# Four hybrid layers: FFN, gated recurrence, mLSTM or windowed attention, per-layer embedding

A Trainium2 kernel in Tile, and a series of changes to it. Each change is traced through the code, then its result is given.

The residual stream stays transposed in four SBUF tiles `h`, and each of four layers runs an FFN, one mixer chosen by `layer % 3`, a second FFN and a gated embedding step. `unit` streams weights through three `wraw` buffers, two units per DMA from the sync queue; ScalarE writes `wh`, gain-scaled where a gain is passed, and VectorE the remainder `wl`, as `split` does for the activations `xh` and `xl`. `gemm_cols` and `gemm_rows` accumulate on TensorE into PSUM banks from a seven-slot pool, `gemm_cols` with two 256-column groups per bank. VectorE and ScalarE evacuate the banks, apply the norm factor and nonlinearity, and `push` prepares the next operands. The waits for data between engines follow from the recorded accesses to tiles; the code places no semaphore by hand.

## The inputs

The reference program's inputs, by name, type and shape:

~~~text
x: float32 [1, 256, 1024]
p: float32 [4, 1, 256, 256]
norm_gains: float32 [4, 4, 1024]
w_ffn_gu: float32 [4, 2, 1024, 5632]
w_ffn_down: float32 [4, 2, 2816, 1024]
w_ple_gate: float32 [4, 1024, 1024]
w_ple_proj: float32 [4, 256, 1024]
hg_lower_bounds: float32 [4, 1024]
hg_w_in: float32 [2, 1024, 4096]
hg_g_norm: float32 [2, 128]
hg_w_out: float32 [2, 1024, 1024]
ml_w_qkvo: float32 [1, 1024, 3072]
ml_w_if: float32 [1, 1024, 8]
ml_b_if: float32 [1, 8]
ml_norm: float32 [1, 1024]
ml_w_out: float32 [1, 1024, 1024]
sw_w_qkv: float32 [1, 1024, 1536]
sw_q_norm: float32 [1, 64]
sw_k_norm: float32 [1, 64]
sw_sinks: float32 [1, 16]
sw_w_o: float32 [1, 1024, 1024]
~~~

## The kernel

This version passes the check below.

~~~python
from contextlib import ExitStack
import numpy as np
import concourse.bass as bass
import concourse.tile as tile
from concourse import mybir
from concourse.masks import make_identity
F32 = mybir.dt.float32
F32R = mybir.dt.float32
I32 = mybir.dt.int32
AF = mybir.ActivationFunctionType
ALU = mybir.AluOpType
AX = mybir.AxisListType
PSUM = bass.MemoryType.PSUM
P = 128
D = 1024
T = 256
NT = T // P
KT = D // P
DEPTH = 4
FF = 2816
FT = FF // P
PLE = 256
EPS = 1e-6
U = 1024
NEG = -1.0e30
HG_H = 8
ML_H, ML_DV = 4, 256
ML_CAP = 15.0
SW_H, SW_G, SW_D = 16, 4, 64
N_GAIN = 4
def kinds():
    return [layer % 3 for layer in range(DEPTH)]
def weight_plan():
    plan = []
    def gu(l, f):
        for j in range(0, FT, 4):
            n = min(4, FT - j)
            c0, w = j * P, n * P
            cols = [(c0, w), (FF + c0, w)]
            if n == 4:
                for k in range(KT):
                    plan.append([("w_ffn_gu", (l, f), k, cols)])
            else:
                for k in range(0, KT, 2):
                    plan.append([("w_ffn_gu", (l, f), k, cols), ("w_ffn_gu", (l, f), k + 1, cols)])
    def halves(name, idx, nk):
        for hf in range(2):
            for k in range(0, nk, 2):
                plan.append([(name, idx, k, [(hf * 512, 512)]), (name, idx, k + 1, [(hf * 512, 512)])])
    def ffn(l, f):
        gu(l, f)
        halves("w_ffn_down", (l, f), FT)
    for l, kind in enumerate(kinds()):
        j = (l // 3,)
        ffn(l, 0)
        if kind == 0:
            for hg in range(2):
                for k in range(KT):
                    plan.append([("hg_w_in", j, k, [(D + hg * 512, 512), (hg * 512, 512)])])
            for c in (2 * D, 3 * D):
                for k in range(KT):
                    plan.append([("hg_w_in", j, k, [(c, U)])])
            halves("hg_w_out", j, KT)
        elif kind == 1:
            for c in (0, D, 2 * D):
                for k in range(KT):
                    plan.append([("ml_w_qkvo", j, k, [(c, U)])])
            halves("ml_w_out", j, KT)
        else:
            for k in range(0, KT, 2):
                plan.append([("sw_w_qkv", j, k, [(D, 512)]), ("sw_w_qkv", j, k + 1, [(D, 512)])])
            for k in range(KT):
                plan.append([("sw_w_qkv", j, k, [(0, U)])])
            halves("sw_w_o", j, KT)
        ffn(l, 1)
        for k in range(PLE // P):
            plan.append([("w_ple_proj", (l,), k, [(0, U)])])
        halves("w_ple_gate", (l,), KT)
    return plan
class Kern:
    def __init__(self, ctx, tc, a):
        self.tc, self.nc, self.a = tc, tc.nc, a
        pool = lambda name, bufs=1, **kw: ctx.enter_context(tc.tile_pool(name=name, bufs=bufs, **kw))
        self.const = pool("const")
        self.wraw = pool("wraw", 3)
        self.wh = pool("wh", 5)
        self.wl = pool("wl", 5)
        self.xs = pool("xs")
        self.act = pool("act")
        self.tmp = pool("tmp")
        self.acc = pool("acc", 7, space=PSUM)
        self.mis = pool("mis", 1, space=PSUM)
        self.n_unit = 0
        self.raw = None
        self.n_name = 0
    def nm(self, s):
        self.n_name += 1
        return f"{s}_{self.n_name}"
    def slab(self, dtype=F32, w=1024):
        return self.act.tile([P, w], dtype, tag="slab", name=self.nm("slab"), bufs=16)
    def small(self, shape, tag, bufs=2, dtype=F32):
        return self.tmp.tile(shape, dtype, tag=tag, name=self.nm(tag), bufs=bufs)
    def s512(self, name):
        return self.tmp.tile([P, 512], F32, tag="s512", name=self.nm(name), bufs=6)
    def bank(self):
        return self.acc.tile([P, 512], F32, tag="acc", name=self.nm("acc"))
    def misc(self):
        return self.mis.tile([P, 512], F32, tag="mis", name=self.nm("mis"))
    def unit(self, scales=None):
        nc = self.nc
        n = self.n_unit
        self.n_unit += 1
        if n % 2 == 0:
            self.raw = self.wraw.tile([P, 2, U], F32, tag="wraw", name=self.nm("wraw"))
            nc.sync.dma_start(out=self.raw, in_=self.a["w_all"][n // 2].rearrange("p (u c) -> p u c", u=2))
        raw = self.raw[:, n % 2, :]
        wh = self.wh.tile([P, U], F32R, tag="wh", name=self.nm("wh"))
        wl = self.wl.tile([P, U], F32R, tag="wl", name=self.nm("wl"))
        if scales is None:
            nc.scalar.copy(out=wh, in_=raw)
            nc.vector.tensor_tensor(out=wl, in0=raw, in1=wh.bitcast(F32), op=ALU.subtract)
        else:
            w = U // len(scales)
            for i, s in enumerate(scales):
                c = slice(i * w, (i + 1) * w)
                nc.scalar.activation(wh[:, c], raw[:, c], AF.Copy, scale=s)
                nc.vector.scalar_tensor_tensor(
                    out=wl[:, c], in0=raw[:, c], scalar=s, in1=wh[:, c].bitcast(F32),
                    op0=ALU.mult, op1=ALU.subtract,
                )
        return wh, wl
    def split(self, hi, lo, src):
        self.nc.scalar.copy(out=hi, in_=src)
        self.nc.vector.tensor_tensor(out=lo, in0=src, in1=hi.bitcast(F32), op=ALU.subtract)
    def mm_w(self, ps, w, c, x, first, last, opens):
        (wh, wl), (xh, xl) = w, x
        mm = self.nc.tensor.matmul
        cs = slice(c, c + P)
        mm(ps, wh[:, cs], xh, start=first and opens, stop=last, skip_group_check=True)
    def mm_x(self, ps, w, c, x, t, first, last):
        (wh, wl), (xh, xl) = w, x
        mm = self.nc.tensor.matmul
        cs, ts = slice(c, c + 512), slice(t * P, (t + 1) * P)
        mm(ps, xh[:, ts], wh[:, cs], start=first, stop=last)
    def gemm_cols(self, x, gain, ncol=U):
        nk = len(x)
        banks = [self.bank() for _ in range(ncol // 256)]
        per = U // ncol
        for k0 in range(0, nk, per):
            w = self.unit(None if gain is None else [gain[:, k0 + i:k0 + i + 1] for i in range(per)])
            for i in range(per):
                k = k0 + i
                for c in range(ncol // P):
                    self.mm_w(banks[c // 2][:, (c % 2) * T:(c % 2 + 1) * T], w, i * ncol + c * P, x[k],
                              k == 0, k == nk - 1, c % 2 == 0)
        return banks
    def gemm_rows(self, x, gain, ncol=U):
        nk = len(x)
        nn = ncol // 512
        banks = [[self.bank() for _ in range(nn)] for _ in range(NT)]
        per = U // ncol
        for k0 in range(0, nk, per):
            w = self.unit([gain[:, k0 + i:k0 + i + 1] for i in range(per)])
            for i in range(per):
                k = k0 + i
                for t in range(NT):
                    for n in range(nn):
                        self.mm_x(banks[t][n], w, i * ncol + n * 512, x[k], t, k == 0, k == nk - 1)
        return banks
    def setup(self):
        nc, c, a = self.nc, self.const, self.a
        self.h = [c.tile([P, 512], F32, tag=f"h{j}", name=f"h{j}") for j in range(4)]
        for j in range(4):
            nc.scalar.dma_start(out=self.h[j].rearrange("p (k t) -> p k t", k=2), in_=a["xT"][j])
        self.gains = c.tile([P, DEPTH * N_GAIN * KT], F32, name="gains")
        nc.scalar.dma_start(out=self.gains, in_=a["gains"])
        ncol = a["cols"].shape[1]
        self.cols = c.tile([P, ncol], F32, name="cols")
        nc.scalar.dma_start(out=self.cols, in_=a["cols"])
        self.ident = c.tile([P, P], F32, name="ident")
        make_identity(nc, self.ident)
        self.ones = c.tile([P, 1], F32, name="ones")
        nc.gpsimd.memset(self.ones, 1.0)
        self.mhalf = c.tile([P, 16], F32, name="mhalf")
        nc.gpsimd.memset(self.mhalf, -0.5)
    def gain(self, l, i):
        o = (l * N_GAIN + i) * KT
        return self.gains[:, o:o + KT]
    def start_norm(self):
        self.x = [None] * KT
        self.ss = self.small([P, T], "ss", 2)
        self.n_ss = 0
    def push(self, j):
        nc = self.nc
        xh = self.xs.tile([P, 512], F32R, tag="xh", name=self.nm("xh"), bufs=6)
        xl = self.xs.tile([P, 512], F32R, tag="xl", name=self.nm("xl"), bufs=6)
        self.split(xh, xl, self.h[j])
        for i in range(2):
            s = slice(i * T, (i + 1) * T)
            self.x[2 * j + i] = (xh[:, s], xl[:, s])
        sq = self.s512("sq")
        nc.scalar.activation(sq, self.h[j], AF.Square)
        if self.n_ss == 0:
            nc.vector.tensor_tensor(out=self.ss, in0=sq[:, :T], in1=sq[:, T:], op=ALU.add)
        else:
            for i in range(2):
                nc.vector.tensor_tensor(out=self.ss, in0=self.ss, in1=sq[:, i * T:(i + 1) * T], op=ALU.add)
        self.n_ss += 1
    def rsqrt_mean(self, out, src, n, w):
        nc = self.nc
        nc.vector.tensor_scalar(out=out, in0=src, scalar1=1.0 / n, scalar2=EPS, op0=ALU.mult, op1=ALU.add)
        nc.gpsimd.tensor_tensor(out=out, in0=out, in1=self.mhalf[:, :w], op=ALU.pow)
    def end_norm(self):
        nc = self.nc
        ps = self.misc()
        for t in range(NT):
            nc.tensor.matmul(ps[:, t:t + 1], self.ss[:, t * P:(t + 1) * P], self.ones, start=True, stop=True)
        rc = self.small([P, NT], "rc", 2)
        self.rsqrt_mean(rc, ps[:, :NT], D, NT)
        pb = self.misc()
        for t in range(NT):
            nc.tensor.matmul(pb[:, t * P:(t + 1) * P], rc[:, t:t + 1].broadcast_to([P, P]), self.ident,
                             start=True, stop=True)
        rb = self.small([P, T], "rb", 2)
        nc.scalar.copy(out=rb, in_=pb[:, :T])
        return self.x, rc, rb
    @staticmethod
    def two(ap):
        return ap.rearrange("p (k t) -> p k t", k=2)
    @staticmethod
    def bc(rb, n=2):
        return rb.rearrange("p (o t) -> p o t", o=1).broadcast_to([P, n, T])
    def ffn(self, l, f):
        nc = self.nc
        x, rc, rb = self.end_norm()
        gain = self.gain(l, 2 * f)
        aT = []
        for j in range(0, FT, 4):
            n = min(4, FT - j)
            banks = self.gemm_cols(x, gain, 2 * n * P)
            ah, al = self.slab(F32R), self.slab(F32R)
            for i in range(n // 2):
                g, u = banks[i], banks[n // 2 + i]
                gs = self.s512("gs")
                nc.vector.tensor_tensor(out=self.two(gs), in0=self.two(g), in1=self.bc(rb), op=ALU.mult)
                nc.scalar.activation(gs, gs, AF.Silu)
                nc.vector.tensor_tensor(out=gs, in0=gs, in1=u, op=ALU.mult)
                s = slice(i * 512, (i + 1) * 512)
                self.split(ah[:, s], al[:, s], gs)
            for i in range(n):
                s = slice(i * T, (i + 1) * T)
                aT.append((ah[:, s], al[:, s]))
        self.start_norm()
        for hf in range(2):
            banks = self.gemm_cols(aT, None, 512)
            for i, b in enumerate(banks):
                j = 2 * hf + i
                y = self.s512("y")
                nc.vector.tensor_tensor(out=self.two(y), in0=self.two(b), in1=self.bc(rb), op=ALU.mult)
                nc.vector.scalar_tensor_tensor(out=self.h[j], in0=y, scalar=0.5, in1=self.h[j],
                                               op0=ALU.mult, op1=ALU.add)
                self.push(j)
    def out_proj(self, oT, gain):
        nc = self.nc
        self.start_norm()
        for hf in range(2):
            banks = self.gemm_cols(oT, gain, 512)
            for i, b in enumerate(banks):
                j = 2 * hf + i
                nc.vector.tensor_tensor(out=self.h[j], in0=b, in1=self.h[j], op=ALU.add)
                self.push(j)
    def ple(self, l):
        nc = self.nc
        x, rc, rb = self.end_norm()
        pt = self.small([P, 512], "pt", 1)
        nc.scalar.dma_start(out=pt, in_=self.a["pT"][:, l * 512:(l + 1) * 512])
        ph = self.xs.tile([P, 512], F32R, tag="ph", name=self.nm("ph"), bufs=1)
        pl = self.xs.tile([P, 512], F32R, tag="pl", name=self.nm("pl"), bufs=1)
        self.split(ph, pl, pt)
        pk = [(ph[:, k * T:(k + 1) * T], pl[:, k * T:(k + 1) * T]) for k in range(2)]
        banks = self.gemm_cols(pk, None, U)
        pw = []
        for i, b in enumerate(banks):
            if i % 2 == 0:
                sl = self.slab()
            w = sl[:, (i % 2) * 512:(i % 2 + 1) * 512]
            nc.scalar.copy(out=w, in_=b)
            pw.append(w)
        last = l == DEPTH - 1
        self.start_norm()
        for hf in range(2):
            banks = self.gemm_cols(x, self.gain(l, 3), 512)
            for i, b in enumerate(banks):
                j = 2 * hf + i
                gs = self.s512("gs")
                nc.vector.tensor_tensor(out=self.two(gs), in0=self.two(b), in1=self.bc(rb), op=ALU.mult)
                nc.scalar.activation(gs, gs, AF.Sigmoid)
                nc.vector.tensor_tensor(out=gs, in0=gs, in1=pw[j], op=ALU.mult)
                nc.vector.tensor_tensor(out=self.h[j], in0=gs, in1=self.h[j], op=ALU.add)
                if last:
                    nc.sync.dma_start(out=self.a["out"][j], in_=self.two(self.h[j]))
                else:
                    self.push(j)
    def gate_out(self, o, ss, gate, t, heads, hd, oh, ol, base):
        nc = self.nc
        ro = self.small([P, 16], "ro", 2)[:, :heads]
        self.rsqrt_mean(ro, ss, hd, heads)
        w = heads * hd
        nc.vector.tensor_tensor(out=o, in0=o, in1=gate, op=ALU.mult)
        o3 = o.rearrange("p (h d) -> p h d", d=hd)
        nc.vector.tensor_tensor(out=o3, in0=o3,
                                in1=ro.rearrange("p (h o) -> p h o", o=1).broadcast_to([P, heads, hd]), op=ALU.mult)
        ps = self.bank()
        for i in range(w // P):
            nc.tensor.transpose(ps[:, i * P:(i + 1) * P], o[:, i * P:(i + 1) * P], self.ident)
        n = w // P
        p3 = ps[:, :w].rearrange("p (k t) -> p k t", t=P)
        hi = oh.rearrange("p (k t) -> p k t", t=T)[:, base:base + n, t * P:(t + 1) * P]
        lo = ol.rearrange("p (k t) -> p k t", t=T)[:, base:base + n, t * P:(t + 1) * P]
        self.split(hi, lo, p3)
    def hg_setup(self):
        nc, c = self.nc, self.const
        o = self.col_of["lb"]
        raw = self.cols[:, o:o + HG_H * DEPTH].rearrange("p (h l) -> p h l", l=DEPTH)
        mx = c.tile([P, HG_H], F32, name="lb_mx")
        nc.vector.tensor_reduce(out=mx, in_=raw, op=ALU.max, axis=AX.X)
        e = c.tile([P, HG_H, DEPTH], F32, name="lb_e")
        b3 = lambda x: x.rearrange("p (h o) -> p h o", o=1).broadcast_to([P, HG_H, DEPTH])
        nc.vector.tensor_tensor(out=e, in0=raw, in1=b3(mx), op=ALU.subtract)
        nc.scalar.activation(e, e, AF.Exp)
        sm = c.tile([P, HG_H], F32, name="lb_sm")
        nc.vector.tensor_reduce(out=sm, in_=e, op=ALU.add, axis=AX.X)
        nc.vector.reciprocal(out=sm, in_=sm)
        nc.vector.tensor_tensor(out=e, in0=e, in1=b3(sm), op=ALU.mult)
        cum = c.tile([P, HG_H, DEPTH], F32, name="lb_cum")
        nc.vector.tensor_copy(out=cum[:, :, 0:1], in_=e[:, :, 0:1])
        for l in range(1, DEPTH):
            nc.vector.tensor_tensor(out=cum[:, :, l:l + 1], in0=cum[:, :, l - 1:l], in1=e[:, :, l:l + 1], op=ALU.add)
        self.lb = c.tile([P, DEPTH, HG_H], F32, name="lb")
        self.omlb = c.tile([P, DEPTH, HG_H], F32, name="omlb")
        for l in range(DEPTH):
            nc.vector.tensor_tensor(out=self.lb[:, l, :].rearrange("p (h o) -> p h o", o=1),
                                    in0=cum[:, :, l:l + 1], in1=e[:, :, 0:1], op=ALU.subtract)
        nc.vector.tensor_scalar(out=self.omlb, in0=self.lb, scalar1=-1.0, scalar2=1.0, op0=ALU.mult, op1=ALU.add)
        self.masks = []
        m = 1
        while m < P:
            f = c.tile([P, P], F32, name=f"maskf{m}")
            nc.gpsimd.memset(f, 1.0)
            nb = P // (2 * m)
            v = f.rearrange("p (b h i) -> p b h i", h=2, i=m)
            nc.gpsimd.memset(v[:, :, 0, :], 0.0)
            fb = f.rearrange("p (b i) -> p b i", i=2 * m)
            nc.gpsimd.affine_select(out=fb, in_=fb, pattern=[[-2 * m, nb], [0, 2 * m]], base=0, channel_multiplier=1,
                                    compare_op=ALU.is_ge, fill=0.0)
            nc.gpsimd.affine_select(out=fb, in_=fb, pattern=[[2 * m, nb], [0, 2 * m]], base=m, channel_multiplier=-1,
                                    compare_op=ALU.is_gt, fill=0.0)
            self.masks.append(f)
            m *= 2
    def hgrn(self, l):
        nc = self.nc
        x, rc, rb = self.end_norm()
        gain = self.gain(l, 1)
        A = [self.slab() for _ in range(3)]
        parts = []
        for hg in range(2):
            banks = self.gemm_cols(x, gain, U)
            g, k, q, qr = [self.slab() for _ in range(4)]
            for i in range(2):
                s = slice(i * 512, (i + 1) * 512)
                nc.vector.tensor_tensor(out=self.two(qr[:, s]), in0=self.two(banks[i]), in1=self.bc(rb), op=ALU.mult)
            nc.scalar.activation(g, qr, AF.Sigmoid)
            nc.scalar.activation(k, qr, AF.Sigmoid, scale=-1.0)
            for i in range(4):
                s, hh = slice(i * T, (i + 1) * T), hg * 4 + i
                om = self.omlb[:, l, hh:hh + 1]
                nc.vector.tensor_scalar(out=g[:, s], in0=g[:, s], scalar1=om, scalar2=self.lb[:, l, hh:hh + 1],
                                        op0=ALU.mult, op1=ALU.add)
                nc.vector.tensor_scalar(out=k[:, s], in0=k[:, s], scalar1=om, scalar2=None, op0=ALU.mult)
            for i in range(2):
                s = slice(i * 512, (i + 1) * 512)
                nc.vector.tensor_tensor(out=self.two(q[:, s]), in0=self.two(banks[2 + i]), in1=self.bc(rb), op=ALU.mult)
            nc.scalar.activation(qr, q, AF.Sigmoid)
            nc.vector.tensor_tensor(out=q, in0=q, in1=qr, op=ALU.mult)
            nc.vector.tensor_tensor(out=qr, in0=q, in1=g, op=ALU.mult)
            parts.append((g, k, q, qr))
        def level(hg, ks, qs, mask, into):
            for t in range(NT):
                ps = self.bank()
                for i in range(4):
                    c = slice(i * T + t * P, i * T + (t + 1) * P)
                    nc.tensor.matmul(ps[:, i * P:(i + 1) * P], ks[:, c], qs[:, c], start=True, stop=True)
                dst = A[t].rearrange("p (h t) -> p h t", t=P)[:, hg * 4:hg * 4 + 4, :]
                src = ps.rearrange("p (h t) -> p h t", t=P)
                mb = mask.rearrange("p (o t) -> p o t", o=1).broadcast_to([P, 4, P])
                if into:
                    nc.vector.copy_predicated(dst, mb.bitcast(I32), src)
                else:
                    nc.vector.tensor_tensor(out=dst, in0=src, in1=mb, op=ALU.mult)
        def levels(hg):
            g, k, q, qr = parts[hg]
            level(hg, k, q, self.ident, False)
            tot, m = g, 1
            while True:
                if m < P:
                    level(hg, k, qr, self.masks[m.bit_length() - 1], True)
                else:
                    ps = self.bank()
                    for i in range(4):
                        c0 = i * T
                        nc.tensor.matmul(ps[:, i * P:(i + 1) * P], k[:, c0:c0 + P], qr[:, c0 + P:c0 + 2 * P],
                                         start=True, stop=True)
                    nc.scalar.copy(out=A[2][:, hg * 512:(hg + 1) * 512], in_=ps)
                    return
                nb = 1024 // (2 * m)
                t3 = tot.rearrange("p (b h) -> p b h", h=2)
                for arr, half in ((qr, 1), (k, 0)):
                    v = arr.rearrange("p (b h i) -> p b h i", h=2, i=m)[:, :, half, :]
                    nc.vector.tensor_tensor(out=v, in0=v, in1=t3[:, :, 1 - half:2 - half].broadcast_to([P, nb, m]),
                                            op=ALU.mult)
                if m < P // 2:
                    new = self.s512("tot")[:, :nb]
                    nc.vector.tensor_tensor(out=new.rearrange("p (b o) -> p b o", o=1), in0=t3[:, :, 0:1],
                                            in1=t3[:, :, 1:2], op=ALU.mult)
                    tot = new
                m *= 2
        levels(0)
        banks = self.gemm_rows(x, gain)
        v = []
        for t in range(NT):
            s = self.slab()
            for n in range(2):
                nc.scalar.activation(s[:, n * 512:(n + 1) * 512], banks[t][n], AF.Copy, scale=rc[:, t:t + 1])
            v.append(s)
        levels(1)
        banks = self.gemm_rows(x, gain)
        gate = []
        for t in range(NT):
            s = self.slab()
            for n in range(2):
                c = slice(n * 512, (n + 1) * 512)
                nc.scalar.activation(s[:, c], banks[t][n], AF.Sigmoid, scale=rc[:, t:t + 1])
                nc.vector.scalar_tensor_tensor(out=s[:, c], in0=banks[t][n], scalar=rc[:, t:t + 1], in1=s[:, c],
                                               op0=ALU.mult, op1=ALU.mult)
            gate.append(s)
        oT = []
        for hg in range(2):
            oh, ol = self.slab(F32R), self.slab(F32R)
            for t in range(NT):
                ps = self.bank()
                for i in range(4):
                    hh = hg * 4 + i
                    c = slice(hh * P, (hh + 1) * P)
                    out = ps[:, i * P:(i + 1) * P]
                    if t == 0:
                        nc.tensor.matmul(out, A[0][:, c], v[0][:, c], start=True, stop=True)
                    else:
                        nc.tensor.matmul(out, A[2][:, c], v[0][:, c], start=True, stop=False)
                        nc.tensor.matmul(out, A[1][:, c], v[1][:, c], start=False, stop=True)
                o = self.s512("o")
                nc.scalar.copy(out=o, in_=ps)
                sq = self.s512("sq")
                nc.scalar.activation(sq, ps, AF.Square)
                ss = self.small([P, 16], "oss", 2)[:, :4]
                nc.vector.tensor_reduce(out=ss, in_=sq.rearrange("p (h d) -> p h d", d=P), op=ALU.add, axis=AX.X)
                self.gate_out(o, ss, gate[t][:, hg * 512:(hg + 1) * 512], t, 4, P, oh, ol, 0)
            for i in range(4):
                s = slice(i * T, (i + 1) * T)
                oT.append((oh[:, s], ol[:, s]))
        gn = self.cols[:, self.col_of["hg_g_norm"] + l // 3:][:, :1]
        self.out_proj(oT, gn.broadcast_to([P, KT]))
    def ml_setup(self):
        nc, c = self.nc, self.const
        self.tri = c.tile([P, T], F32, name="tri")
        nc.gpsimd.memset(self.tri, 0.0)
        nc.gpsimd.affine_select(out=self.tri[:, :P], in_=self.tri[:, :P], pattern=[[1, P]], base=0,
                                channel_multiplier=-1, compare_op=ALU.is_ge, fill=NEG)
        self.sel = c.tile([4, 4, P], F32, name="sel")
        nc.gpsimd.memset(self.sel, 1.0)
        nc.gpsimd.affine_select(out=self.sel, in_=self.sel, pattern=[[-1, 4], [0, P]], base=0, channel_multiplier=1,
                                compare_op=ALU.is_equal, fill=0.0)
        self.zrow = c.tile([4, T], F32, name="zrow")
        nc.gpsimd.memset(self.zrow, 0.0)
    def mlstm(self, l):
        nc = self.nc
        j = l // 3
        x, rc, rb = self.end_norm()
        gain = self.gain(l, 1)
        wraw = self.small([P, KT * 8], "wif", 1)
        nc.scalar.dma_start(out=wraw, in_=self.a["w_if"][j])
        wf, wh, wl = self.slab(), self.slab(F32R), self.slab(F32R)
        nc.vector.memset(wf, 0.0)
        for k in range(KT):
            dst = wf[:, k * P:k * P + 64].rearrange("p (a b) -> p a b", b=32)[:, :, 0:4]
            src = wraw[:, k * 8:(k + 1) * 8].rearrange("p (a b) -> p a b", b=4)
            nc.vector.tensor_scalar(out=dst, in0=src, scalar1=gain[:, k:k + 1], scalar2=None, op0=ALU.mult)
        self.split(wh, wl, wf)
        pg = self.misc()
        for k in range(KT):
            self.mm_w(pg[:, :T], (wh, wl), k * P, x[k], k == 0, k == KT - 1, True)
        z = self.slab()[:36, :T]
        nc.vector.memset(z, 0.0)
        bcol = self.cols[:, self.col_of["b_if"] + j:][:, :1]
        b15 = self.small([P, 1], "b15", 1)
        nc.vector.tensor_scalar(out=b15, in0=bcol, scalar1=1.0 / ML_CAP, scalar2=None, op0=ALU.mult)
        for r in (0, 32):
            rs = slice(r, r + 4)
            nc.vector.tensor_tensor(out=z[rs], in0=pg[rs, :T], in1=rb[rs], op=ALU.mult)
            nc.scalar.activation(z[rs], z[rs], AF.Tanh, scale=1.0 / ML_CAP, bias=b15[rs])
        rows = [self.slab() for _ in range(3)]
        ig, sp, lf, b, m, r = (rows[i // 4][0:4, (i % 4) * T:(i % 4 + 1) * T] for i in range(6))
        nc.vector.tensor_scalar(out=ig, in0=z[0:4], scalar1=ML_CAP, scalar2=None, op0=ALU.mult)
        nc.scalar.activation(sp, z[32:36], AF.Exp, scale=-ML_CAP)
        nc.scalar.activation(sp, sp, AF.Ln, bias=1.0)
        nc.vector.tensor_scalar(out=lf, in0=sp, scalar1=-1.0, scalar2=None, op0=ALU.mult)
        for t in range(NT):
            ts = slice(t * P, (t + 1) * P)
            nc.vector.tensor_tensor_scan(b[:, ts], lf[:, ts], self.zrow[:, ts], 0.0, ALU.add, ALU.add)
        nc.vector.tensor_tensor_scan(m, lf, ig, 0.0, ALU.add, ALU.max)
        nc.vector.tensor_tensor(out=r, in0=b, in1=m, op=ALU.subtract)
        cr = rows[2][0:4, :5 * P]
        nc.vector.tensor_tensor(out=cr[:, 0:T], in0=ig, in1=b, op=ALU.subtract)
        nc.vector.tensor_scalar(out=cr[:, T:T + P], in0=cr[:, 0:P], scalar1=b[:, P - 1:P], scalar2=None, op0=ALU.add)
        nc.scalar.activation(cr[:, T + P:], m, AF.Exp, scale=-1.0)
        pc = self.misc()
        for i in range(5):
            nc.tensor.transpose(pc[:, i * 4:(i + 1) * 4], cr[:, i * P:(i + 1) * P], self.ident[:4, :4])
        cc = self.small([P, 20], "ccol", 1)
        nc.vector.tensor_copy(out=cc, in_=pc[:, :20])
        E0, E1 = self.slab(), self.slab()
        for hp in range(2):
            pr = self.misc()
            for i in range(2):
                nc.tensor.matmul(pr[:, i * T:(i + 1) * T], self.sel[:, 2 * hp + i, :], r, start=True, stop=True)
            for i in range(2):
                hh = 2 * hp + i
                e0 = E0[:, hh * T:(hh + 1) * T]
                e1 = E1[:, hh * P:(hh + 1) * P]
                nc.vector.tensor_tensor(out=e0, in0=pr[:, i * T:(i + 1) * T], in1=self.tri, op=ALU.add)
                nc.vector.tensor_tensor(out=e1, in0=pr[:, i * T + P:(i + 1) * T], in1=self.tri[:, :P], op=ALU.add)
                nc.scalar.activation(e0[:, :P], e0[:, :P], AF.Exp, bias=cc[:, hh:hh + 1])
                nc.scalar.activation(e0[:, P:], e0[:, P:], AF.Exp, bias=cc[:, 8 + hh:9 + hh])
                nc.scalar.activation(e1, e1, AF.Exp, bias=cc[:, 4 + hh:5 + hh])
        banks = self.gemm_cols(x, gain, U)
        q, k = self.slab(), self.slab()
        for i in range(2):
            s = slice(i * 512, (i + 1) * 512)
            nc.vector.tensor_tensor(out=self.two(q[:, s]), in0=self.two(banks[i]), in1=self.bc(rb), op=ALU.mult)
            nc.vector.scalar_tensor_tensor(out=self.two(k[:, s]), in0=self.two(banks[2 + i]), scalar=float(P) ** -0.5,
                                           in1=self.bc(rb), op0=ALU.mult, op1=ALU.mult)
        for hp in range(2):
            ps = self.bank()
            for i in range(2):
                c = (2 * hp + i) * T
                nc.tensor.matmul(ps[:, i * T:(i + 1) * T], k[:, c:c + P], q[:, c:c + T], start=True, stop=True)
            s = slice(hp * 512, (hp + 1) * 512)
            nc.vector.tensor_tensor(out=E0[:, s], in0=E0[:, s], in1=ps, op=ALU.mult)
        ps = self.bank()
        for hh in range(4):
            c = hh * T + P
            nc.tensor.matmul(ps[:, hh * P:(hh + 1) * P], k[:, c:c + P], q[:, c:c + P], start=True, stop=True)
        nc.vector.tensor_tensor(out=E1[:, :512], in0=E1[:, :512], in1=ps, op=ALU.mult)
        banks = self.gemm_rows(x, gain)
        va = []
        W = ML_DV + 1
        for t in range(NT):
            s = self.act.tile([P, ML_H, W], F32, tag="va", name=self.nm("va"), bufs=2)
            nc.vector.memset(s[:, :, ML_DV:W], 1.0)
            for n in range(2):
                nc.scalar.activation(s[:, 2 * n:2 * n + 2, :ML_DV],
                                     banks[t][n].rearrange("p (h d) -> p h d", d=ML_DV), AF.Copy, scale=rc[:, t:t + 1])
            va.append(s)
        hout = [self.slab() for _ in range(NT)]
        hss = [self.small([P, 16], "oss", 2) for _ in range(NT)]
        for t in range(NT):
            for hh in range(ML_H):
                ps = self.bank()
                out = ps[:, :W]
                c = hh * T + t * P
                nc.tensor.matmul(out, E0[:, c:c + P], va[0][:, hh, :], start=True, stop=t == 0)
                if t == 1:
                    nc.tensor.matmul(out, E1[:, hh * P:(hh + 1) * P], va[1][:, hh, :], start=False, stop=True)
                den = self.small([P, 1], "den", 3)
                dcol = self.small([P, 1], "dcol", 3)
                nc.vector.tensor_copy(out=dcol, in_=ps[:, ML_DV:W])
                nc.vector.scalar_tensor_tensor(out=den, in0=dcol, scalar=-1.0, in1=dcol,
                                               op0=ALU.mult, op1=ALU.max)
                e = 12 + 4 * t + hh
                nc.vector.tensor_tensor(out=den, in0=den, in1=cc[:, e:e + 1], op=ALU.max)
                nc.vector.reciprocal(out=den, in_=den)
                o = hout[t][:, hh * ML_DV:(hh + 1) * ML_DV]
                nc.scalar.activation(o, ps[:, :ML_DV], AF.Copy, scale=den)
                sq = self.s512("sq")
                nc.scalar.activation(sq[:, :ML_DV], o, AF.Square, accum_out=hss[t][:, hh:hh + 1])
        banks = self.gemm_rows(x, gain)
        gate = []
        for t in range(NT):
            s = self.slab()
            for n in range(2):
                nc.scalar.activation(s[:, n * 512:(n + 1) * 512], banks[t][n], AF.Sigmoid, scale=rc[:, t:t + 1])
            gate.append(s)
        oT = []
        for g in range(2):
            oh, ol = self.slab(F32R), self.slab(F32R)
            for t in range(NT):
                s = slice(g * 512, (g + 1) * 512)
                self.gate_out(hout[t][:, s], hss[t][:, 2 * g:2 * g + 2], gate[t][:, s], t, 2, ML_DV, oh, ol, 0)
            for i in range(4):
                s = slice(i * T, (i + 1) * T)
                oT.append((oh[:, s], ol[:, s]))
        o = self.col_of["ml_norm"] + j * KT
        self.out_proj(oT, self.cols[:, o:o + KT])
    def sw_setup(self):
        nc, c = self.nc, self.const
        iot = c.tile([P, T], I32, name="iot")
        nc.gpsimd.iota(iot, pattern=[[1, T]], base=-P, channel_multiplier=-1)
        self.nd = c.tile([P, T], F32, name="nd")
        nc.vector.tensor_copy(out=self.nd, in_=iot)
        nc.gpsimd.affine_select(out=self.nd, in_=self.nd, pattern=[[-1, T]], base=P, channel_multiplier=1,
                                compare_op=ALU.is_ge, fill=NEG)
        nc.gpsimd.affine_select(out=self.nd, in_=self.nd, pattern=[[1, T]], base=0, channel_multiplier=-1,
                                compare_op=ALU.is_gt, fill=NEG)
        self.sinks = c.tile([P, SW_H], F32, name="sinks")
        self.qg = c.tile([P, 1], F32, name="qg")
    def head_norm(self, src, n):
        nc = self.nc
        w = n * SW_D
        sq = self.slab()[:, :w]
        nc.scalar.activation(sq, src, AF.Square)
        ss = self.small([P, 16], "oss", 2)[:, :n]
        nc.vector.tensor_reduce(out=ss, in_=sq.rearrange("p (h d) -> p h d", d=SW_D), op=ALU.add, axis=AX.X)
        ro = self.small([P, 16], "ro", 2)[:, :n]
        self.rsqrt_mean(ro, ss, SW_D, n)
        s3 = src.rearrange("p (h d) -> p h d", d=SW_D)
        nc.vector.tensor_tensor(out=s3, in0=s3, in1=ro.rearrange("p (h o) -> p h o", o=1).broadcast_to([P, n, SW_D]),
                                op=ALU.mult)
    def swa(self, l):
        nc = self.nc
        j = l // 3
        x, rc, rb = self.end_norm()
        gain = self.gain(l, 1)
        nc.scalar.dma_start(out=self.sinks, in_=self.a["sinks"][j:j + 1, :].broadcast_to([P, SW_H]))
        o = self.col_of["sw_q_norm"] + j
        nc.vector.tensor_scalar(out=self.qg, in0=self.cols[:, o:o + 1], scalar1=SW_D ** -0.5, scalar2=None,
                                op0=ALU.mult)
        kg = self.cols[:, self.col_of["sw_k_norm"] + j:][:, :1]
        banks = self.gemm_rows(x, gain, 512)
        kT = self.slab()
        v = []
        for t in range(NT):
            kn = self.small([P, 256], "s256", 4)
            nc.scalar.activation(kn, banks[t][0][:, :256], AF.Copy, scale=rc[:, t:t + 1])
            vv = self.small([P, 256], "s256", 4)
            nc.scalar.activation(vv, banks[t][0][:, 256:], AF.Copy, scale=rc[:, t:t + 1])
            v.append(vv)
            self.head_norm(kn, SW_G)
            kd = self.s512("kd")
            nc.vector.tensor_copy(
                out=kd.rearrange("p (g c d) -> p g c d", g=SW_G, c=2),
                in_=kn.rearrange("p (g o d) -> p g o d", g=SW_G, o=1).broadcast_to([P, SW_G, 2, SW_D]))
            ps = self.bank()
            for g in range(SW_G):
                nc.tensor.transpose(ps[:, g * P:(g + 1) * P], kd[:, g * P:(g + 1) * P], self.ident)
            nc.scalar.activation(kT.rearrange("p (g t) -> p g t", t=T)[:, :, t * P:(t + 1) * P],
                                 ps.rearrange("p (g t) -> p g t", t=P), AF.Copy, scale=kg)
        banks = self.gemm_rows(x, gain)
        qT = [self.slab() for _ in range(NT)]
        for t in range(NT):
            qn = self.slab()
            for n in range(2):
                nc.scalar.activation(qn[:, n * 512:(n + 1) * 512], banks[t][n], AF.Copy, scale=rc[:, t:t + 1])
            self.head_norm(qn, SW_H)
            for n in range(2):
                ps = self.bank()
                for i in range(4):
                    c = (4 * n + i) * P
                    nc.tensor.transpose(ps[:, i * P:(i + 1) * P], qn[:, c:c + P], self.ident)
                nc.scalar.activation(qT[t][:, n * 512:(n + 1) * 512], ps, AF.Copy, scale=self.qg)
        oH = [self.slab(F32R) for _ in range(2)]
        oL = [self.slab(F32R) for _ in range(2)]
        for g in range(SW_G):
            po = self.bank()
            for t in range(NT):
                nk = P * (t + 1)
                s = self.slab()
                for i in range(4):
                    hh = 4 * g + i
                    r = slice(SW_D * (hh % 2), SW_D * (hh % 2) + SW_D)
                    if i % (4 // (t + 1)) == 0:
                        ps = self.bank()
                    c = (i % (4 // (t + 1))) * nk
                    nc.tensor.matmul(ps[:, c:c + nk], qT[t][r, (hh // 2) * P:(hh // 2 + 1) * P],
                                     kT[r, g * T:g * T + nk], start=True, stop=True)
                    slope = 2.0 ** (-8.0 * (hh + 1) / SW_H)
                    nc.vector.scalar_tensor_tensor(out=s[:, i * nk:(i + 1) * nk], in0=self.nd[:, T - nk:], scalar=slope,
                                                   in1=ps[:, c:c + nk], op0=ALU.mult, op1=ALU.add)
                st = self.small([P, 16], "st", 2)
                mx, nm, sm, es = (st[:, 4 * i:4 * i + 4] for i in range(4))
                s3 = s[:, :4 * nk].rearrange("p (h k) -> p h k", k=nk)
                sk = self.sinks[:, 4 * g:4 * g + 4]
                nc.vector.tensor_reduce(out=mx, in_=s3, op=ALU.max, axis=AX.X)
                nc.vector.tensor_tensor(out=mx, in0=mx, in1=sk, op=ALU.max)
                nc.vector.tensor_scalar(out=nm, in0=mx, scalar1=-1.0, scalar2=None, op0=ALU.mult)
                nc.vector.tensor_tensor(out=es, in0=sk, in1=mx, op=ALU.subtract)
                nc.scalar.activation(es, es, AF.Exp)
                for i in range(4):
                    sl = s[:, i * nk:(i + 1) * nk]
                    nc.scalar.activation(sl, sl, AF.Exp, bias=nm[:, i:i + 1], accum_out=sm[:, i:i + 1])
                nc.vector.tensor_tensor(out=sm, in0=sm, in1=es, op=ALU.add)
                nc.vector.reciprocal(out=sm, in_=sm)
                for i in range(4):
                    sl = s[:, i * nk:(i + 1) * nk]
                    nc.vector.tensor_scalar(out=sl, in0=sl, scalar1=sm[:, i:i + 1], scalar2=None, op0=ALU.mult)
                for b in range(t + 1):
                    pp = self.bank()
                    for i in range(4):
                        nc.tensor.transpose(pp[:, i * P:(i + 1) * P], s[:, i * nk + b * P:i * nk + (b + 1) * P],
                                            self.ident)
                    pT = self.s512("pTs")
                    nc.vector.tensor_copy(out=pT, in_=pp)
                    p4 = pT.rearrange("p (a c q) -> p a c q", a=2, c=2)
                    for par in range(2):
                        nc.tensor.matmul(po[SW_D * par:SW_D * par + SW_D, t * T:(t + 1) * T],
                                         v[b][:, g * SW_D:(g + 1) * SW_D], p4[:, :, par, :],
                                         start=b == 0, stop=b == t)
            dst = slice((g % 2) * 512, (g % 2 + 1) * 512)
            hi = oH[g // 2][:, dst].rearrange("p (k t q) -> p k t q", k=2, t=NT)
            lo = oL[g // 2][:, dst].rearrange("p (k t q) -> p k t q", k=2, t=NT)
            src = po.rearrange("p (t k q) -> p k t q", t=NT, k=2)
            for k in range(2):
                self.split(hi[:, k], lo[:, k], src[:, k])
        oT = []
        for k in range(KT):
            s = slice((k % 4) * T, (k % 4 + 1) * T)
            oT.append((oH[k // 4][:, s], oL[k // 4][:, s]))
        self.out_proj(oT, None)
    def run(self, col_of):
        self.col_of = col_of
        self.setup()
        self.start_norm()
        for j in range(4):
            self.push(j)
        self.hg_setup()
        self.ml_setup()
        self.sw_setup()
        for l, kind in enumerate(kinds()):
            self.ffn(l, 0)
            (self.hgrn, self.mlstm, self.swa)[kind](l)
            self.ffn(l, 1)
            self.ple(l)
def by_tile(v):
    v = np.asarray(v)
    n = v.shape[-1] // P
    return np.ascontiguousarray(np.moveaxis(v.reshape(-1, n, P), 2, 0).reshape(P, -1))
def lay_out(inp):
    inp = {k: np.asarray(v) for k, v in inp.items()}
    plan = weight_plan()
    assert len(plan) % 2 == 0
    w_all = np.empty((len(plan) // 2, P, 2, U), np.float32)
    for n, segs in enumerate(plan):
        dst, at = w_all[n // 2, :, n % 2], 0
        for name, idx, k, cols in segs:
            m = inp[name][idx][k * P:(k + 1) * P]
            for c, w in cols:
                dst[:, at:at + w] = m[:, c:c + w]
                at += w
        assert at == U
    arrays = {
        "w_all": w_all.reshape(len(plan) // 2, P, 2 * U),
        "xT": np.ascontiguousarray(inp["x"][0].T.reshape(4, 2, P, T).transpose(0, 2, 1, 3)),
        "pT": np.ascontiguousarray(
            inp["p"][:, 0].transpose(0, 2, 1).reshape(DEPTH, 2, P, T).transpose(2, 0, 1, 3).reshape(P, -1)),
        "gains": by_tile(inp["norm_gains"]),
        "w_if": np.ascontiguousarray(
            inp["ml_w_if"].reshape(-1, KT, P, 8).transpose(0, 2, 1, 3).reshape(-1, P, KT * 8)),
        "sinks": np.ascontiguousarray(inp["sw_sinks"]),
    }
    cols, col_of, at = [], {}, 0
    def add(name, a):
        nonlocal at
        col_of[name] = at
        cols.append(np.asarray(a, np.float32))
        at += a.shape[1]
    add("lb", np.ascontiguousarray(
        inp["hg_lower_bounds"].reshape(DEPTH, HG_H, P).transpose(2, 1, 0).reshape(P, -1)))
    add("hg_g_norm", by_tile(inp["hg_g_norm"]))
    add("ml_norm", by_tile(inp["ml_norm"]))
    nb = inp["ml_b_if"].shape[0]
    b = np.zeros((P, nb), np.float32)
    b[0:4] = inp["ml_b_if"][:, :4].T
    b[32:36] = inp["ml_b_if"][:, 4:].T
    add("b_if", b)
    for n in ("sw_q_norm", "sw_k_norm"):
        add(n, np.concatenate([inp[n].T] * 2, 0))
    arrays["cols"] = np.ascontiguousarray(np.concatenate(cols, 1))
    return arrays, col_of
def kernel(**inputs):
    import concourse.bacc as bacc
    from concourse.bass_utils import run_bass_kernel_spmd as launch
    arrays, col_of = lay_out(inputs)
    nc = bacc.Bacc("TRN2", target_bir_lowering=False, num_devices=1)
    a = {n: nc.dram_tensor(f"in_{n}", v.shape, F32, kind="ExternalInput").ap() for n, v in arrays.items()}
    a["out"] = nc.dram_tensor("outT", (4, P, 2, T), F32, kind="ExternalOutput").ap()
    with tile.TileContext(nc) as tc, ExitStack() as ctx:
        Kern(ctx, tc, a).run(col_of)
    r = launch(nc, [{f"in_{n}": v for n, v in arrays.items()}], core_ids=[0])
    o = np.asarray(r.results[0]["outT"])
    return np.ascontiguousarray(o.transpose(0, 2, 1, 3).reshape(D, T).T).reshape(1, T, D)
~~~

## The check

Each version is built for the chip and then run in the instruction-level simulator with its race detector on. The run must end, and the outputs must be finite and agree with the reference within bounds. A version can fail by a data race (a PSUM bank conflict among them), a semaphore race, a deadlock, NaN or inf, wrong values, a read of memory that it has not written, or a refusal by the build. The simulator fills memory that was never written with NaN and refuses most reads of bytes that still belong to an earlier tile. Tile gives a tile its slot at its first write; tiles of one tag take their slots in the order in which the code first writes them, while other ready work may be reordered; a deadlock over slots is found when the kernel is built.

## Change 1, to the kernel above

~~~diff
--- before.py
+++ after.py
@@ -5,7 +5,7 @@
 from concourse import mybir
 from concourse.masks import make_identity
 F32 = mybir.dt.float32
-F32R = mybir.dt.float32
+F32R = mybir.dt.float32r
 I32 = mybir.dt.int32
 AF = mybir.ActivationFunctionType
 ALU = mybir.AluOpType
@@ -136,12 +136,16 @@
         (wh, wl), (xh, xl) = w, x
         mm = self.nc.tensor.matmul
         cs = slice(c, c + P)
-        mm(ps, wh[:, cs], xh, start=first and opens, stop=last, skip_group_check=True)
+        mm(ps, wh[:, cs], xh, start=first and opens, stop=False, skip_group_check=True)
+        mm(ps, wh[:, cs], xl, start=False, stop=False, skip_group_check=True)
+        mm(ps, wl[:, cs], xh, start=False, stop=last, skip_group_check=True)
     def mm_x(self, ps, w, c, x, t, first, last):
         (wh, wl), (xh, xl) = w, x
         mm = self.nc.tensor.matmul
         cs, ts = slice(c, c + 512), slice(t * P, (t + 1) * P)
-        mm(ps, xh[:, ts], wh[:, cs], start=first, stop=last)
+        mm(ps, xh[:, ts], wh[:, cs], start=first, stop=False)
+        mm(ps, xh[:, ts], wl[:, cs], start=False, stop=False)
+        mm(ps, xl[:, ts], wh[:, cs], start=False, stop=last)
     def gemm_cols(self, x, gain, ncol=U):
         nk = len(x)
         banks = [self.bank() for _ in range(ncol // 256)]
~~~

The change makes `F32R` the type `float32r` and has `mm_w` and `mm_x` each issue three matmuls, hi by hi and the two hi by lo products, into one accumulation. Two things are to be checked: whether every two column groups sharing a bank in `gemm_cols` keep their partial sums under `start=first and opens`, and whether `unit` and `split` leave in `wl` and `xl` what rounding removed from `wh` and `xh`.

In `gemm_cols` an even group `c` and the odd group after it use columns 0:256 and 256:512 of one 2 KiB bank, and `opens` is true only for the even one. At `k == 0` its first matmul carries `start` and, being 128 partitions wide, clears the written bits of the whole bank. Tile serializes the matmuls into one bank in code order, and the Trainium skill's page "PSUM — Partial Sum Buffer" says matmuls complete in program order and, without that flag, overwrite where the bit is clear and add where it is set. So the odd group's first product overwrites, every later one adds, and no later `k` clears anything.

`unit` and `split` write the high tile on ScalarE as `float32r`. VectorE then reads the stored bytes through `bitcast(F32)` and subtracts them in fp32 from the same source, times the gain where one applies; the dependency on the high tile orders the two. High plus low restores the operand up to the rounding of the low tile, which is `float32r` too, and `mm_w` and `mm_x` omit only `wl` times `xl`, a product of two remainders. Both types take 4 bytes, so no pool grows.

Verdict: it passes the check.

Result: the version passed the check.

## Change 2, to the kernel above

~~~diff
--- before.py
+++ after.py
@@ -141,7 +141,9 @@
         (wh, wl), (xh, xl) = w, x
         mm = self.nc.tensor.matmul
         cs, ts = slice(c, c + 512), slice(t * P, (t + 1) * P)
-        mm(ps, xh[:, ts], wh[:, cs], start=first, stop=last)
+        mm(ps, xh[:, ts], wh[:, cs], start=first, stop=False)
+        mm(ps, xh[:, ts], wl[:, cs], start=False, stop=False)
+        mm(ps, xl[:, ts], wh[:, cs], start=False, stop=last)
     def gemm_cols(self, x, gain, ncol=U):
         nk = len(x)
         banks = [self.bank() for _ in range(ncol // 256)]
@@ -198,7 +200,7 @@
         for i in range(2):
             s = slice(i * T, (i + 1) * T)
             self.x[2 * j + i] = (xh[:, s], xl[:, s])
-        sq = self.s512("sq")
+        sq = self.small([P, 512], "sq", 2)
         nc.scalar.activation(sq, self.h[j], AF.Square)
         if self.n_ss == 0:
             nc.vector.tensor_tensor(out=self.ss, in0=sq[:, :T], in1=sq[:, T:], op=ALU.add)
~~~

The change has `mm_x` add the products with `wl` and `xl` while `F32R` stays `float32`, and gives `sq` in `push` its own tag with two buffers. Two things are to be checked: whether `wl` and `xl` hold finite remainders that leave the sums of `gemm_rows` right, and whether all pools, with the two `sq` buffers added beside `s512`, fit in a partition of SBUF.

With `F32R` equal to `float32`, `nc.scalar.copy(out=hi, in_=src)` drops no bits, so the subtraction in `split` leaves 0 in `lo`. In `unit`, `wh` and the `scalar_tensor_tensor` behind `wl` both start from `raw` times the same gain, so `wl` is zero or a last-bit remainder. All columns of both are written before `mm_x` reads them, and the bank is opened once by `start=first`. The added products are finite and leave the sums right.

`push` now takes `self.small([P, 512], "sq", 2)`, 2 x 2 KiB, while `s512` keeps 6 x 2 KiB for its other callers. In KiB, `tmp` needs 12 for `s512`, 4 for `s256`, 4 for `sq`, 2 each for `ss`, `rb` and `pt`, and 1 for the small tags: 27.

The other pools hold `const` 19.4, `wraw` 24, `wh` 20, `wl` 20, `xs` 28 and `act` 72.1, together 183.5. The Trainium skill's page "SBUF — State Buffer" gives about 208 usable per partition. About 24.5 remain, so `tmp` cannot be placed.

Verdict: the build refuses it.

Result: the version was refused by the build.

~~~text
ValueError: Not enough space for pool "tmp" with 27 kb per partition, max_allocated=0 in MemoryType.SB. There was 24.34375 kb per partition left
  Pool allocated at kernel.py:83
  line 806, in kernel: with tile.TileContext(nc) as tc, ExitStack() as ctx:
~~~

## Change 3, on top of change 1

This one passes the check and is taken as given; a later change starts from it.

~~~diff
--- before.py
+++ after.py
@@ -143,9 +143,7 @@
         (wh, wl), (xh, xl) = w, x
         mm = self.nc.tensor.matmul
         cs, ts = slice(c, c + 512), slice(t * P, (t + 1) * P)
-        mm(ps, xh[:, ts], wh[:, cs], start=first, stop=False)
-        mm(ps, xh[:, ts], wl[:, cs], start=False, stop=False)
-        mm(ps, xl[:, ts], wh[:, cs], start=False, stop=last)
+        mm(ps, xh[:, ts], wh[:, cs], start=first, stop=last)
     def gemm_cols(self, x, gain, ncol=U):
         nk = len(x)
         banks = [self.bank() for _ in range(ncol // 256)]
~~~

## Change 4, on top of change 3

~~~diff
--- before.py
+++ after.py
@@ -5,7 +5,7 @@
 from concourse import mybir
 from concourse.masks import make_identity
 F32 = mybir.dt.float32
-F32R = mybir.dt.float32r
+F32R = mybir.dt.float32
 I32 = mybir.dt.int32
 AF = mybir.ActivationFunctionType
 ALU = mybir.AluOpType
~~~

The change sets `F32R` back to `float32`, leaving three products in `mm_w` and one in `mm_x`. Two things are to be checked: whether `xh` and `wh` now carry the full value that the single product of `mm_x` needs, and whether the products with `xl` and `wl` in `mm_w` add only a correct remainder to each bank of `gemm_cols`.

`split` runs `nc.scalar.copy(out=hi, in_=src)` from fp32 to fp32, so `xh` holds all of `src`. `gemm_rows` calls `unit` with gain columns, and `wh` is `raw` times the gain with one fp32 rounding. Each bank of `gemm_rows` belongs to one pair `t`, `n`: the matmul at `k == 0` has `start=first` and the seven after it add. The single product of `mm_x` is the fp32 product itself, so nothing is missing from it.

In `mm_w` the low operands are `src` minus an equal `hi`, which is 0, and `raw` minus an equal `wh`, also 0; with a gain, `wl` is the difference of two fp32 forms of the same product, zero or a last-bit remainder. `bitcast(F32)` on an fp32 tile changes no byte, and every column of `wl` and `xl` is written, so both extra products are finite. Only the even group's first product at `k == 0` carries `start`; the odd group overwrites its cleared columns and then adds. Each bank of `gemm_cols` ends with the fp32 sum, and 4-byte tiles leave the pool sizes unchanged.

Verdict: it passes the check.

Result: the version passed the check.

## Change 5, to the kernel above

~~~diff
--- before.py
+++ after.py
@@ -516,9 +516,11 @@
         for t in range(NT):
             ts = slice(t * P, (t + 1) * P)
             nc.vector.tensor_tensor_scan(b[:, ts], lf[:, ts], self.zrow[:, ts], 0.0, ALU.add, ALU.add)
+        m = self.small([4, T], "mrow", 1)
         nc.vector.tensor_tensor_scan(m, lf, ig, 0.0, ALU.add, ALU.max)
+        r = self.small([4, T], "rrow", 1)
         nc.vector.tensor_tensor(out=r, in0=b, in1=m, op=ALU.subtract)
-        cr = rows[2][0:4, :5 * P]
+        cr = self.small([4, 5 * P], "crow", 1)
         nc.vector.tensor_tensor(out=cr[:, 0:T], in0=ig, in1=b, op=ALU.subtract)
         nc.vector.tensor_scalar(out=cr[:, T:T + P], in0=cr[:, 0:P], scalar1=b[:, P - 1:P], scalar2=None, op0=ALU.add)
         nc.scalar.activation(cr[:, T + P:], m, AF.Exp, scale=-1.0)
@@ -590,7 +592,7 @@
                 nc.vector.reciprocal(out=den, in_=den)
                 o = hout[t][:, hh * ML_DV:(hh + 1) * ML_DV]
                 nc.scalar.activation(o, ps[:, :ML_DV], AF.Copy, scale=den)
-                sq = self.s512("sq")
+                sq = self.small([P, 512], "sq", 2)
                 nc.scalar.activation(sq[:, :ML_DV], o, AF.Square, accum_out=hss[t][:, hh:hh + 1])
         banks = self.gemm_rows(x, gain)
         gate = []
~~~

The change moves `m`, `r` and `cr` in `mlstm` out of the `rows` slabs into tiles with their own tags, and gives `sq` there its own tag with two buffers. Two things are to be checked: whether the `rows` slabs that are no longer written leave the order of `slab` slots sound, and whether all pools, with `mrow`, `rrow`, `crow` and `sq` added, fit in a partition of SBUF.

`rows` still names three `slab` tiles, but only `rows[0]` is written: `ig`, `sp`, `lf` and `b` fill its four 256-column ranges. `m` and `r` are rebound before their first use and `cr` is a new tile, so `rows[1]` and `rows[2]` receive no write. A tile gets its slot at its first write, so these two take none of the 16 `slab` slots, and `E0` and `E1` follow `rows[0]` in order. The new `cr` is written over 0:256, 256:384 and 384:640 before the transposes read it. The slab order is sound.

A tile of 4 partitions still reserves its row bytes on all 128. In KiB, `mrow` and `rrow` add 1 each, `crow` 2.5 and the two `sq` buffers 4, while `s512` keeps its six. `tmp` held 23: `s512` 12, `s256` 4, `ss`, `rb` and `pt` 2 each, small tags 1. It now needs 31.5.

`const`, `wraw`, `wh`, `wl`, `xs` and `act` take 183.5 of the about 208 usable by the Trainium skill's page "SBUF — State Buffer". About 24.5 remain; the three rows alone would bring `tmp` to 27.5 and `sq` alone to 27, both over that, so `tmp` has no room.

Verdict: the build refuses it.

Result: the version was refused by the build.

~~~text
ValueError: Not enough space for pool "tmp" with 31.5 kb per partition, max_allocated=0 in MemoryType.SB. There was 24.34375 kb per partition left
  Pool allocated at kernel.py:83
  line 806, in kernel: with tile.TileContext(nc) as tc, ExitStack() as ctx:
~~~
